# A change to a kernel

A Trainium2 kernel in raw Bass. Each change is traced through the code before it is run; then its result is given, and at the end why.

## The inputs

From the reference program:

~~~python
D_MODEL = 1024
BATCH = 1
SEQ = 256
DEPTH = 2
CHUNK = 64
HEAD_DIM = 64
SWA_HEADS = 8
SWA_KV_HEADS = 2
SWA_GROUP = SWA_HEADS // SWA_KV_HEADS
SWA_WINDOW = 128
SWA_WIN_CHUNKS = (SWA_WINDOW + CHUNK - 1) // CHUNK
RWKV_HEADS = 4
RWKV_W_RANK = 64
RWKV_A_RANK = 64
RWKV_G_RANK = 128
RWKV_GN_EPS = 64e-5
FOX_HEADS = 4
FOX_BLOCK = 128
DSA_HEADS = 4
IDX_HEADS = 4
IDX_DIM = 64
DSA_TOPK_MAX = 256
DSA_BLOCK = 128
D_FF = 2816
N_EXPERTS = 8
TOP_K = 2
D_FF_EXPERT = 1408
N_DENSE = (DEPTH + 1) // 2
N_MOE = DEPTH // 2
N_BRANCHES = 4
DN_ALPHA = (2 * DEPTH) ** 0.25
DN_BETA = (8 * DEPTH) ** -0.25
LN_EPS = 1e-5
ATTN_SCALE = HEAD_DIM ** -0.5
IDX_SCALE = IDX_DIM ** -0.5
IDX_W_SCALE = IDX_HEADS ** -0.5
SWA_Q = SWA_HEADS * HEAD_DIM
SWA_KV = SWA_KV_HEADS * HEAD_DIM
RWKV_W = RWKV_HEADS * HEAD_DIM
FOX_W = FOX_HEADS * HEAD_DIM
DSA_W = DSA_HEADS * HEAD_DIM
MIX_WIDTHS = (SWA_Q, RWKV_W, FOX_W, DSA_W)
MIX_WIDTH = SWA_Q + RWKV_W + FOX_W + DSA_W
D_IN = sum(IN_GROUPS)
def setup_inputs(seed=0):
    out = dict(first_inputs(seed))
    for name, value in second_inputs(seed + 1).items():
        if name != "x":
            out[name + "_2"] = value
    return out
def setup_inputs(seed=0):
    import zlib
    import numpy as np
    out = dict(_drawn_inputs(seed))
    spreads = {}
    factors = {'swa_sinks': 8.0,
     'rwkv_w_up': 8.0,
     'rwkv_a0': 7.995,
     'rwkv_k_k': 8.0,
     'rwkv_k_a': 3.975,
     'rwkv_gn_g': 4.98,
     'rwkv_gn_b': 7.933,
     'gate_bias': 3.769,
     'router_b': 4.769,
     'b_mod_2': 2.89,
     'norm_mix_2': 8.0,
     'moba_q_norm_2': 8.0,
     'moba_k_norm_2': 8.0,
     'moba_out_norm_2': 8.0,
     'diff_q_norm_2': 8.0,
     'diff_k_norm_2': 8.0,
     'diff_lambda_2': 4.545,
     'diff_subln_2': 8.0,
     'norm_ffn_2': 7.114}
    for name, (base, spread) in spreads.items():
        noise = np.random.default_rng([zlib.crc32(name.encode()), seed]).standard_normal(out[name].shape)
        drawn = base * np.exp(spread * noise) if base else spread * noise
        out[name] = __import__('jax').numpy.asarray(drawn.astype(out[name].dtype))
    for name, factor in factors.items():
        out[name] = (out[name] * factor).astype(out[name].dtype)
    return out
~~~

## The kernel

This version passes the check below. Parts that the changes do not touch are left out, as marked.

~~~python
from contextlib import ExitStack, contextmanager
import math
import numpy as np
import concourse.bass as bass
from concourse import mybir
F32 = mybir.dt.float32
U32 = mybir.dt.uint32
I32 = mybir.dt.int32
ALU = mybir.AluOpType
ACT = mybir.ActivationFunctionType
AX = mybir.AxisListType.X
P = 128
D = 1024
KT = D // P
SEQ = 256
NT = SEQ // P
DEPTH = 2
# ... lines 18 to 20 left out
FF = 1408
UNIT_FF = 256
FT = FF // P
# ... lines 24 to 29 stand in the diff
TWO_PI_B = float(np.floor((2 * math.pi - TWO_PI_A) * 2.0 ** 21) / 2.0 ** 21)
TWO_PI_C = 2 * math.pi - TWO_PI_A - TWO_PI_B
# ... lines 32 to 42 left out
SLOTS = 6
SLOT = 2048
UNIT = 256
MOD_HOME = {("ffn1", 0): 0, ("ffn2", 0): 1}
PACK = 3 * P
KEYS = [(0, P), (P, SEQ)]
MOD_UNITS = 6 * D // UNIT
# ... lines 50 to 52 left out
HEAD_GAINS = {"moba_q": "moba_q_norm_2", "moba_k": "moba_k_norm_2", "diff_q": "diff_q_norm_2",
# ... lines 54 to 57 left out
class Signals:
# ... lines 59 to 62 left out
        self.turn = None
    def sem(self, kind):
        if kind not in self.sems:
            self.sems[kind] = self.ctx.enter_context(self.nc.semaphore(kind))
        return self.sems[kind]
    def made(self, kind, *key, by=1):
        self.count[kind] = self.count.get(kind, 0) + by
        self.value[(kind, key)] = (self.count[kind], self.turn is not None)
        return self.sem(kind), by
    def also(self, kind, *key):
        self.value[(kind, key)] = (self.count[kind], self.turn is not None)
    def credit(self, kind):
        return self.known.per_turn[kind] if self.known and kind in CREDITED else 0
    def ready(self, kind, *key, back=0):
        value, looped = self.known.value[(kind, key)] if self.known else (1, False)
        if looped:
            step = self.known.per_turn[kind]
            return self.sem(kind), self.turn * step + (value + self.credit(kind) - back * step)
        return self.sem(kind), value
    @contextmanager
    def turns(self, eng, n, inner=None):
        before = dict(self.count)
        with eng.Fori(0, n) as turn:
            if inner is None:
                self.turn = turn
                yield turn
            else:
                with eng.Fori(0, inner) as place:
                    self.turn = turn * inner + place
                    yield place
        self.turn = None
        for kind, c in self.count.items():
            if c > before.get(kind, 0):
                self.per_turn[kind] = c - before.get(kind, 0)
def build(nc, a, out, known):
    with ExitStack() as ctx:
        S = Signals(nc, ctx, known)
        made, ready = S.made, S.ready
        def sb(name, shape, dt=F32):
            return ctx.enter_context(nc.sbuf_tensor(name, shape, dt))
        ring = sb("ring", [P, SLOTS, SLOT])
        x = sb("x", [P, NT, D])
        xT = sb("xT", [P, KT, SEQ])
        oT = sb("oT", [P, 10, SEQ])
# ... lines 107 to 111 left out
        router = sb("router", [P, KT, N_EXP])
# ... lines 113 to 115 left out
        ident = sb("ident", [P, P])
# ... lines 117 to 126 left out
        small = sb("small", [P, 256])
# ... lines 128 to 131 left out
        ARENA = 27700
        arena = sb("arena", [P, ARENA])
        psum = ctx.enter_context(nc.psum_tensor("psum", [P, 8, 512], F32))
        top = [0]
        def view(*shape, parts=P, at=None):
            n = int(np.prod(shape))
            o = top[0] if at is None else at
            if at is None:
                top[0] += n
            assert o + n <= ARENA, (o, n)
            v = arena[0:parts, o:o + n]
            names = "abcde"[:len(shape)]
            if len(shape) > 1:
                v = v.rearrange("p (%s) -> p %s" % (" ".join(names), " ".join(names)),
                                **{k: s for k, s in zip(names, shape)})
            return v
# ... lines 148 to 163 left out
        Wp, Wi, av, gv, sq, kp = [view(2, SEQ) for _ in range(6)]
# ... lines 165 to 175 left out
        top[0] = branch_end
# ... lines 177 to 183 left out
        top[0] = 0
        wb_last = view(5, D)
        prod = view(2, 2, 512)
        mergedT = view(KT, SEQ, at=10 * D)
# ... lines 188 to 202 stand in the diff
        logit = small[:, 32:48].rearrange("p (t e) -> p t e", t=NT)
        top8 = small[:, 48:64].rearrange("p (t e) -> p t e", t=NT)
# ... lines 205 to 211 stand in the diff
        m8 = small[:, 144:152]
        ss16, rt16, ri16 = [small[:, 152 + 16 * i:168 + 16 * i] for i in range(3)]
# ... lines 214 to 219 left out
        top[0] = 2560
# ... lines 221 to 235 left out
        top[0] = ARENA - 3 * SLOT - MOD_UNITS * UNIT
# ... lines 237 to 256 left out
        def kview(w):
            return w.rearrange("(k p) c -> p k c", p=P)
# ... lines 259 to 287 left out
        def dense_units(name, w1, w3, w2):
            for s in range(FFN_STEPS):
# ... lines 290 to 301 stand in the diff
        for l in range(DEPTH):
            segments += [("in2", l), ("out2", l), ("ffn2", l)]
# ... lines 304 to 307 left out
        def slot_of():
            n = [0]
            def take():
                n[0] += 1
                return (n[0] - 1) % SLOTS
            return take
        def barrier_of(eng):
            n = [0]
            def come():
                n[0] += 1
                eng.drain()
                eng.sem_inc(S.sem("phase_over"), 1)
                eng.wait_ge(S.sem("phase_over"), 4 * n[0])
            return come
        block = ctx.enter_context(nc.Block())
# ... lines 323 to 325 left out
        def _(sp):
            take = slot_of()
# ... lines 328 to 362 stand in the diff
                        load(unit, parts)
            for t in range(NT):
                sp.wait_ge(*ready("dve", "acc", "ffn2", DEPTH - 1, t))
                sp.dma_start(out[0, t * P:(t + 1) * P, :], x[:, t, :]).then_inc(S.sem("stored"), 16)
            sp.wait_ge(S.sem("stored"), 16 * NT)
        @block.gpsimd
        def _(pool):
            barrier = barrier_of(pool)
            def step(ins, *key):
                ins.then_inc(*made("pool", *key))
                pool.wait_ge(S.sem("pool"), S.count["pool"])
# ... lines 374 to 456 left out
            for kind in CREDITED:
                if known:
                    pool.sem_inc(S.sem(kind), known.per_turn[kind])
            for b in range(N_BARRIERS):
                barrier()
# ... lines 462 to 469 stand in the diff
                    turn_tables(0)
# ... lines 471 to 476 left out
        def _(act):
            barrier = barrier_of(act)
            def step(ins, *key):
                ins.then_inc(*made("act", *key))
            def two(v):
                return v.rearrange("p (a b) -> p a b", a=2)
            def dma(dst, src):
                act.dma_start(dst, src).then_inc(*made("param", by=16))
# ... lines 485 to 488 left out
            def keep_mod_rows(l):
                act.wait_ge(*ready("pe_job", "mod_rows", l, 0))
                step(act.copy(mod_rows[0:97, 0:4, :].rearrange("p c f -> p (c f)"),
                              psum[0:97, 2:4, :].rearrange("p b f -> p (b f)")), "mod_kept", l)
                act.wait_ge(*ready("pe_job", "mod_rows", l, 1))
                step(act.copy(mod_rows[0:97, 4:6, :].rearrange("p c f -> p (c f)"), psum[0:97, 1, :]), "mod_kept", l)
                act.wait_ge(*ready("act", "mod_kept", l))
                for g in range(4):
                    act.dma_start(mod_turned[12 * g:12 * g + 12, :], mod_rows[32 * g:32 * g + 1]
                                  .rearrange("o c (s f) -> o (c s) f", f=P)).then_inc(*made("mod_turned", l, by=16))
# ... lines 499 to 503 left out
            def dense(key):
                for s in range(FFN_STEPS):
                    act.wait_ge(*ready("pe_job", "h1", *key, s))
# ... lines 507 to 535 stand in the diff
                    gates_done[0] += 1
# ... lines 537 to 568 left out
            def turned(l, i):
# ... lines 570 to 605 left out
            for l in range(DEPTH):
# ... lines 607 to 700 left out
                if l == 0:
                    act.wait_ge(*ready("dve", "angles"))
# ... lines 703 to 709 stand in the diff
                    norm_root(1, "ln2", l)
# ... lines 711 to 713 left out
            def row_sum(which, l, t):
                act.wait_ge(*(ready("dve", "res", l, t) if which == "ffn" else ready("dve", "ln", "ln2", 1, t) if l == 0
# ... lines 716 to 792 left out
            for l in range(DEPTH):
# ... lines 794 to 879 left out
                warm_roots("ffn", l)
                row_sum("ffn", l, 0)
# ... lines 882 to 888 stand in the diff
            take = slot_of()
            def job(ins, *key):
                ins.then_inc(*made("pe_job", *key))
            def unit(*key):
                slot = take()
                pe.wait_ge(*ready("slot%d" % slot, "unit", *key))
# ... lines 895 to 897 left out
            def turn(src, tag, t, made_by=None):
# ... lines 899 to 958 left out
            def channel_tile(dst, w, c0, m, act_t=xT):
                for k in range(KT):
                    ins = pe.matmul(dst, w[:, k * 256 + c0:k * 256 + c0 + m], act_t[:, k, :],
                                    start=(k == 0), stop=(k == KT - 1))
                return ins
# ... lines 964 to 983 left out
            def first_step(key, hand_over):
                wt = [unit(key, w, 0) for w in ("w1", "w3")]
# ... lines 986 to 996 left out
            def dense(key, hand_over):
                first_step(key, hand_over)
                w2 = unit(key, "w2", 0)
                for s in range(1, FFN_STEPS):
                    for i, (w, what, eng) in enumerate((("w1", "silu", "act"), ("w3", "g", "dve"))):
# ... lines 1002 to 1004 left out
                        wt = unit(key, w, s)
# ... lines 1006 to 1009 left out
                    if s < FFN_STEPS - 1:
                        down(key, s - 1, w2)
                        w2 = unit(key, "w2", s)
# ... lines 1013 to 1017 left out
                down(key, last, w2_last, (0,))
                if key in MOD_HOME:
# ... lines 1020 to 1035 stand in the diff
                pe.matmul(psum[:, 5, 0:8], before[:], assigned[:, 0, :], start=True, stop=True)
                pe.matmul(psum[:, 5, 8:16], ones[:], assigned[:, 0, :], start=True, stop=False)
                pe.matmul(psum[:, 5, 8:16], before[:], assigned[:, 1, :], start=False, stop=True)
# ... lines 1039 to 1097 stand in the diff
                    for k2 in range(4):
# ... lines 1099 to 1588 left out
        def _(dve):
            barrier = barrier_of(dve)
            def step(ins, *key):
                ins.then_inc(*made("dve", *key))
                dve.wait_ge(S.sem("dve"), S.count["dve"])
            def xstep(ins, *key):
                ins.then_inc(*made("x_dve", *key))
                value = S.count["x_dve"] + S.credit("x_dve")
                dve.wait_ge(S.sem("x_dve"), S.turn * (known.per_turn["x_dve"] if known else 1) + value)
            def free(ins, *key):
                ins.then_inc(*made("dve", *key))
            def two(v):
                return v.rearrange("p (a b) -> p a b", a=2)
# ... lines 1602 to 1633 left out
            def dense(key):
# ... lines 1635 to 1645 left out
            def add_dense(seg, l, t):
                key = (seg, l)
                dve.wait_ge(*(ready("pe_job", "sum", *key) if t == 0 else ready("pe_job", "down", *key, FFN_STEPS - 1)))
                for h in range(2):
                    xh = x[:, t, h * 512:h * 512 + 512]
                    ys = psum[:, 4 + 2 * t + h, :]
                    if seg == "ffn1":
                        step(dve.scalar_tensor_tensor(out=xh, in0=xh, scalar=ALPHA, in1=ys, op0=ALU.mult,
                                                      op1=ALU.add), "acc", *key, t)
                    else:
# ... lines 1656 to 1673 stand in the diff
                                       .broadcast_to([P, NT, 2, N_EXP]),
                                       idxf[:, :, 0:2].unsqueeze(3).broadcast_to([P, NT, 2, N_EXP]), ALU.is_equal))
                step(dve.tensor_tensor(assigned[:], onehot[:, :, 0, :], onehot[:, :, 1, :], ALU.add), "assigned")
                dve.wait_ge(*ready("pe_job", "ranks"))
# ... lines 1678 to 1713 stand in the diff
                    step(dve.tensor_scalar(ang[:, 1, t * 8:t * 8 + 8], invf[:], ang[:, 0, t:t + 1], None, ALU.mult))
                for dst, quarter in ((1, 0.0), (2, 0.25)):
                    src = ang[:, 1, :] if dst == 1 else ang[:, 0, :]
                    if dst == 1:
                        step(dve.tensor_copy(ang[:, 0, :], ang[:, 1, :]))
                        src = ang[:, 0, :]
# ... lines 1720 to 1851 left out
            for l in range(DEPTH):
# ... lines 1853 to 1976 left out
                for qt, (k0, nk) in enumerate(KEYS):
# ... lines 1978 to 1989 left out
                    for rnd in range(TOPK // 8):
                        step(dve.max(m8, src))
                        step(dve.match_replace(picked[:, rnd % 2, 0:nk], m8, src, TAKEN))
                        src = picked[:, rnd % 2, 0:nk]
# ... lines 1994 to 2018 left out
                if l == 1:
                    for t in range(NT):
                        step(dve.tensor_scalar(acc[:, t, :], x[:, t, :], ALPHA, None, ALU.mult))
                    dve.wait_ge(*ready("pe_job", "router"))
# ... lines 2023 to 2030 left out
                    dve.wait_ge(*ready("act", "router_exp"))
# ... lines 2032 to 2038 stand in the diff
                    dve.wait_ge(*ready("rows", "ln2", 0))
# ... lines 2040 to 2169 left out
    _, known = program(arrays, None, bacc)
    nc, _ = program(arrays, known, bacc)
    r = run(nc, [arrays], core_ids=[0])
    return r.results[0]["out_0"]
~~~

## The check

Each version is built for the chip and then run in the instruction-level simulator with its race detector on. The run must end, and the outputs must be finite and agree with the reference within bounds. A version can fail by a data race, a semaphore race, a deadlock, NaN or inf, wrong values, a read of memory that it has not written, or a refusal by the build. The simulator fills memory that was never written with NaN and refuses most reads of bytes that still belong to an earlier tile.

## Change 1, to the kernel above

~~~diff
--- before.py
+++ after.py
@@ -24,6 +24,14 @@
 STEPS = (FT + 1) // 2
 FFN_STEPS = 2 * FF // UNIT_FF
 N_EXP = 8
+ROOM = 96
+GRP = 32
+SETS, SET = 2, 4
+GROUPS = SET * ROOM // GRP
+WIDE = SET * ROOM
+X_SLOTS, AHEAD = 11, 6
+BEFORE_MOE = DEPTH * (13 + 16 + 4) + 3 * FFN_STEPS
+BLOCKS = (FT + 1) // 2
 IN_SWA, IN_RWKV, IN_FOX, IN_DSA, IN_GATE = 0, 768, 1792, 2564, 3272
 TOPK = 64
 TWO_PI_A = 6.28125
@@ -188,15 +196,23 @@
         top[0] = 0
         sil = view(2, 512)
         gT = view(3, 512)
-        xgT, yb = view(KT, P), view(D)
-        gather, scatter, scatterT = view(NT, P), view(NT, P), view(NT, P)
-        acc = view(NT, D)
-        number, before = view(P), view(P)
-        number_i = view(P).bitcast(I32)
+        top[0] = 0
+        xgT, yb = view(KT, WIDE), view(2, 3, 512)
+        number, before = view(WIDE), view(P)
         onehot, ranked, assigned = view(NT, 2, N_EXP), view(NT, 2, N_EXP), view(NT, N_EXP)
-        rank, over, turn_of, slot1, found, found_slot, found_wt = [view(NT, 2) for _ in range(7)]
-        most, slot_now, wt_now, rounds = view(2), view(NT), view(NT), view(2)
-        rounds_i = view(2).bitcast(I32)
+        rank, over, code = [view(NT, 2) for _ in range(3)]
+        most, rounds, rounds_i = view(2), view(2), view(2).bitcast(I32)
+        xsil, other = view(3, 256), view(WIDE)
+        assert top[0] <= 8192
+        top[0] = 8192 + 672
+        hT, hx, acc, scatterT = view(FT, WIDE), view(2, 3, 256), view(NT, D), view(3, SEQ)
+        assert top[0] <= ARENA - 3 * SLOT - MOD_UNITS * UNIT + NT * D
+        top[0] = ARENA - 3 * SLOT - MOD_UNITS * UNIT + 2 * NT * D
+        x_slots = [view(SLOT) for _ in range(X_SLOTS - SLOTS - 2)]
+        gather, scatter = view(NT, WIDE), view(NT, WIDE)
+        number_i = scatter[:, 0, :].bitcast(I32)
+        x_slots = ([ring[:, (i + BEFORE_MOE) % SLOTS, :] for i in range(SLOTS)] + [oT[:, 0:8, :].rearrange("p a b -> p (a b)"),
+                                                            xT[:].rearrange("p a b -> p (a b)")] + x_slots)
         stat = small[:, 0:24].rearrange("p (t h s) -> p t h s", t=NT, h=2)
         mv = small[:, 24:28].rearrange("p (t s) -> p t s", t=NT)
         sd, rs = small[:, 28:30], small[:, 30:32]
@@ -205,7 +221,7 @@
         idx8 = small[:, 64:80].rearrange("p (t e) -> p t e", t=NT)
         idxf = small[:, 80:96].rearrange("p (t e) -> p t e", t=NT)
         wts = small[:, 96:100].rearrange("p (t e) -> p t e", t=NT)
-        e2, turn_no = small[:, 100:102], small[:, 102:103]
+        e2 = small[:, 100:102]
         comb, picks = small[:, 104:106], small[:, 106:110].rearrange("p (t e) -> p t e", t=NT)
         mx, nm, den, es, rc = [small[:, 208 + 8 * i:216 + 8 * i].rearrange("p (b q h) -> p b q h", b=2, q=NT)
                                for i in range(5)]
@@ -290,12 +306,29 @@
                 yield (name, "w1", s), [(0, UNIT_FF, kview(w1)[:, :, s * UNIT_FF:(s + 1) * UNIT_FF])]
                 yield (name, "w3", s), [(0, UNIT_FF, kview(w3)[:, :, s * UNIT_FF:(s + 1) * UNIT_FF])]
                 yield (name, "w2", s), [(None, D, kview(w2)[:, 2 * s:2 * s + 2, :])]
-        def ffn_units(name, w1, w3, w2):
-            for s in range(STEPS):
-                n = min(2, FT - 2 * s)
-                yield (name, "w1", s), [(0, n * P, kview(w1)[:, :, s * 256:s * 256 + n * P])]
-                yield (name, "w3", s), [(0, n * P, kview(w3)[:, :, s * 256:s * 256 + n * P])]
-                yield (name, "w2", s), [(None, D, kview(w2)[:, 2 * s:2 * s + n, :])]
+        def expert_units():
+            ks = [a[n][0].rearrange("e (k p) c -> p e k c", p=P) for n in ("exp_w1", "exp_w3")]
+            fs = a["exp_w2"][0].rearrange("e (f p) d -> p e f d", p=P)
+            for q in range(SETS):
+                es_ = slice(SET * q, SET * q + SET)
+                for c in range(BLOCKS - 1):
+                    for w, src in zip(("w1", "w3"), ks):
+                        for kp in range(KT // 2):
+                            yield (w, q, c, kp), [(2, 0, 256, src[:, es_, 2 * kp:2 * kp + 2, 256 * c:256 * c + 256])]
+                for kp in range(KT // 2):
+                    yield ("w13", q, kp), [(2, P * i, P, src[:, es_, 2 * kp:2 * kp + 2, FF - P:FF])
+                                           for i, src in enumerate(ks)]
+                for d in range(2):
+                    for j in range(FT):
+                        yield ("w2", q, d, j), [(1, 0, 512, fs[:, es_, j, 512 * d:512 * d + 512])]
+        x_units = list(expert_units())
+        x_place = {key: u for u, (key, _) in enumerate(x_units)}
+        assert len(x_units) % X_SLOTS == 0
+        def x_dmas(u):
+            return SET * len(x_units[u][1])
+        def x_landed(u, turn):
+            mine = range(u % X_SLOTS, len(x_units), X_SLOTS)
+            return turn * (16 * sum(x_dmas(v) for v in mine)) + 16 * sum(x_dmas(v) for v in mine if v <= u)
         segments = []
         for l in range(DEPTH):
             segments += [("in", l), ("gate", l), ("out", l), ("ffn1", l) if l == 0 else ("moe", l)]
@@ -328,35 +361,48 @@
             order = []
             for t in range(NT):
                 sp.dma_start(x[:, t, :], a["x"][0, t * P:(t + 1) * P, :]).then_inc(*made("x_in%d" % t, by=16))
-            def load(unit, parts, loop=""):
+            def load(unit, parts):
                 slot = take()
                 if len(order) >= SLOTS:
-                    old, old_back = order[-SLOTS]
-                    sp.wait_ge(*ready("x_pe" if loop else "pe_job", "unit", *old, back=old_back))
+                    sp.wait_ge(*ready("pe_job", "unit", *order[-SLOTS][0]))
                 for c0, n, src in parts:
                     k = src.shape[1]
                     if c0 is None:
                         dst = ring[:, slot, 0:k * D].rearrange("p (k c) -> p k c", k=k)
                     else:
                         dst = ring[:, slot, :].rearrange("p (k c) -> p k c", k=KT)[:, :, c0:c0 + n]
-                    inc = made(loop + "slot%d" % slot, "unit", *unit, by=16)
-                    sp.dma_start(dst, src).then_inc(*inc)
+                    sp.dma_start(dst, src).then_inc(*made("slot%d" % slot, "unit", *unit, by=16))
                 order.append((unit, 0))
             for seg, l in segments:
                 if seg in ("ffn1", "ffn2"):
                     for unit, parts in dense_units((seg, l), *dense_weights(seg, l)):
                         load(unit, parts)
                 elif seg == "moe":
-                    sp.wait_ge(*ready("pe_job", "unit", *order[-1][0]))
+                    def load_expert_unit(u):
+                        slot = x_slots[u % X_SLOTS]
+                        for n, c0, w, src in x_units[u][1]:
+                            dst = slot.rearrange("p (e k c) -> p e k c", e=SET, k=n)
+                            for x_ in range(SET):
+                                sp.dma_start(dst[:, x_, :, c0:c0 + w] if n > 1 else dst[:, x_, 0, c0:c0 + w],
+                                             src[:, x_]).then_inc(S.sem("x_slot%d" % (u % X_SLOTS)), 16)
+                    assert len(order) == BEFORE_MOE
+                    for u in range(AHEAD):
+                        sp.wait_ge(*ready("pe_job", "unit", *order[u - SLOTS][0]))
+                        load_expert_unit(u)
                     sp.wait_ge(*ready("dve", "rounds"))
-                    n_rounds = sp.value_load(rounds_i[0:1, 0:1], min_val=1, max_val=2)
-                    with S.turns(sp, n_rounds, N_EXP) as e:
-                        here = list(ffn_units(("moe", l), a["exp_w1"][0, e], a["exp_w3"][0, e], a["exp_w2"][0, e]))
-                        del order[:]
-                        order.extend([(unit, 1) for unit, _ in here[-SLOTS:]])
-                        for unit, parts in here:
-                            load(unit, parts, "x_")
+                    sp.wait_ge(*ready("pe_job", "router"))
+                    n_rounds = sp.value_load(rounds_i[0:1, 0:1], min_val=1, max_val=3)
+                    n = len(x_units)
+                    with S.turns(sp, n_rounds):
+                        for u in range(AHEAD, n + AHEAD):
+                            if u >= X_SLOTS:
+                                sp.wait_ge(*ready("x_pe", "unit", *x_units[u - X_SLOTS][0]))
+                            else:
+                                sp.wait_ge(*ready("x_pe", "unit", *x_units[u - X_SLOTS + n][0], back=1))
+                            load_expert_unit(u % n)
                     sp.wait_ge(*ready("pe_job", "spread", 0, 0))
+                    for u in range(AHEAD):
+                        sp.wait_ge(S.sem("x_slot%d" % u), x_landed(u, n_rounds))
                     del order[:]
                 else:
                     for unit, parts in unit_list((seg, l)):
@@ -462,8 +508,8 @@
                 if b == BARRIERS_1 - 1:
                     fetch_modulation(0)
                 if b == 2 * BARRIERS_1 - 1:
-                    step(pool.iota(number_i[:], [[1, P]], base=0, channel_multiplier=0))
-                    step(pool.tensor_copy(number[:], number_i[:]))
+                    step(pool.iota(number_i, [[1, WIDE]], base=0, channel_multiplier=0))
+                    step(pool.tensor_copy(number[:], number_i))
                     step(pool.memset(before[:], 1.0))
                     pool.affine_select(out=before[:], in_=before[:], compare_op=ALU.is_ge, fill=0.0, base=-1,
                                        pattern=[[1, P]], channel_multiplier=-1).then_inc(*made("pool", "numbers"))
@@ -507,29 +553,60 @@
                     if s >= 2:
                         act.wait_ge(*ready("dve", "g", *key, s - 2))
                     step(act.activation(sil[:, s % 2, :], psum[:, (2 * s) % 4, :], ACT.Silu), "silu", *key, s)
-            def ffn(seg, l):
-                if seg == "moe":
-                    act.wait_ge(*ready("pe_job", "gather0"))
-                    step(act.copy(xgT[:].rearrange("p (b k) c -> p b (k c)", b=2), psum[:, 6:8, :]), "xg0")
-                    act.wait_ge(*ready("dve", "rounds"))
-                    n_turns = act.value_load(rounds_i[0:1, 1:2], min_val=N_EXP, max_val=2 * N_EXP)
-                    with S.turns(act, n_turns):
-                        for s in range(STEPS):
-                            n = P * min(2, FT - 2 * s)
-                            act.wait_ge(*ready("x_pe", "h1", s))
-                            act.wait_ge(*ready("x_dve", "g", (s - 2) % STEPS, back=0 if s >= 2 else 1))
-                            act.activation(sil[:, s % 2, 0:n], psum[:, (2 * s) % 4, 0:n], ACT.Silu)\
-                                .then_inc(*made("x_act", "silu", s))
-                        act.wait_ge(*ready("x_pe", "down", STEPS - 1))
-                        act.copy(yb[:].rearrange("p (b c) -> p b c", b=2), psum[:, 4:6, :])\
-                            .then_inc(*made("x_act", "yb"))
-                        act.wait_ge(*ready("x_pe", "gather"))
-                        act.copy(xgT[:].rearrange("p (b k) c -> p b (k c)", b=2), psum[:, 6:8, :])\
-                            .then_inc(*made("x_act", "xg"))
-                else:
-                    dense((seg, l))
-                    if (seg, l) in MOD_HOME:
-                        keep_mod_rows(MOD_HOME[(seg, l)])
+            def experts():
+                act.wait_ge(*ready("dve", "rounds"))
+                n_rounds = act.value_load(rounds_i[0:1, 0:1], min_val=1, max_val=3)
+                def xstep(ins, *key):
+                    ins.then_inc(*made("x_act", *key))
+                def keep_tokens(q):
+                    for k in range(0, KT, 2):
+                        act.wait_ge(*ready("x_pe", "gather", q, k))
+                        xstep(act.copy(xgT[:, k, :], psum[:, 6, 0:WIDE]), "xg", q, k)
+                def gate_block(q, c):
+                    n = 256 if c < BLOCKS - 1 else P
+                    act.wait_ge(*ready("x_pe", "h3", q, c))
+                    if c > 0 or q > 0:
+                        act.wait_ge(*ready("x_dve", "g", *((q, c - 1) if c > 0 else (q - 1, BLOCKS - 1))))
+                    else:
+                        act.wait_ge(*ready("x_dve", "g", SETS - 1, BLOCKS - 1, back=1))
+                    xstep(act.activation(xsil[:, :, 0:n], psum[:, 3 * (c % 2):3 * (c % 2) + 3, 0:n], ACT.Silu),
+                          "silu", q, c)
+                def keep_block(q, c):
+                    n = min(2, FT - 2 * c)
+                    act.wait_ge(*ready("x_pe", "turned", q, c))
+                    xstep(act.copy(hT[:, 2 * c:2 * c + n, :], psum[:, 6:6 + n, 0:WIDE]), "hT", q, c)
+                def keep_scatter(q):
+                    act.wait_ge(*ready("x_pe", "scatterT", q))
+                    xstep(act.copy(scatterT[:, 0:2, :], psum[:, 6, :].rearrange("p (a b) -> p a b", a=2)),
+                          "scatterT", q)
+                    xstep(act.copy(scatterT[:, 2, :], psum[:, 7, 0:SEQ]), "scatterT", q)
+                def keep_rows_of(q, d):
+                    act.wait_ge(*ready("x_pe", "y", q, d))
+                    xstep(act.copy(yb[:, d], psum[:, 3 * d:3 * d + 3, :]), "y", q, d)
+                with S.turns(act, n_rounds):
+                    keep_tokens(0)
+                    for q in range(SETS):
+                        gate_block(q, 0)
+                        gate_block(q, 1)
+                        keep_block(q, 0)
+                        gate_block(q, 2)
+                        keep_block(q, 1)
+                        gate_block(q, 3)
+                        keep_block(q, 2)
+                        keep_scatter(q)
+                        gate_block(q, 4)
+                        keep_block(q, 3)
+                        keep_block(q, 4)
+                        gate_block(q, 5)
+                        keep_block(q, 5)
+                        if q + 1 < SETS:
+                            keep_tokens(q + 1)
+                        keep_rows_of(q, 0)
+                        keep_rows_of(q, 1)
+            def feed_forward(seg, l):
+                dense((seg, l))
+                if (seg, l) in MOD_HOME:
+                    keep_mod_rows(MOD_HOME[(seg, l)])
             def gates(l, n, banks):
                 for _ in range(n):
                     j = gates_done[0] % 16
@@ -703,7 +780,10 @@
                     for side, sign in ((0, -1.0), (1, 1.0)):
                         step(act.activation(trig_sin[:, :, side, :], two(ang[:, 1, :]), ACT.Sin, scale=sign))
                     step(act.activation(trig_cos[:], two(ang[:, 2, :]), ACT.Sin), "trig")
-                ffn("ffn1" if l == 0 else "moe", l)
+                if l == 0:
+                    feed_forward("ffn1", 0)
+                else:
+                    experts()
                 if l == 0:
                     warm_roots("ln2", l)
                     norm_root(0, "ln2", l)
@@ -882,7 +962,7 @@
                 modulate("ffn", l, 0)
                 row_sum("ffn", l, 1)
                 modulate("ffn", l, 1)
-                ffn("ffn2", l)
+                feed_forward("ffn2", l)
         @block.tensor
         def _(pe):
             barrier = barrier_of(pe)
@@ -1020,16 +1100,6 @@
                     add_mod(MOD_HOME[key], 1)
                 down(key, last - 1, w2, (1,))
                 down(key, last, w2_last, (1,))
-            def gather_tokens():
-                for k in range(KT):
-                    for t in range(NT):
-                        ins = pe.matmul(psum[:, 6 + k // 4, (k % 4) * P:(k % 4) * P + P], x[:, t, k * P:k * P + P],
-                                        gather[:, t, :], start=(t == 0), stop=(t == NT - 1))
-                return ins
-            def turn_scatter():
-                for t in range(NT):
-                    ins = pe.transpose(psum[:, 4, t * P:t * P + P], scatter[:, t, :], ident[:])
-                return ins
             def experts():
                 pe.wait_ge(*ready("pool", "numbers"))
                 pe.wait_ge(*ready("dve", "assigned"))
@@ -1039,59 +1109,137 @@
                 pe.matmul(psum[:, 5, 16:24], ones[:], assigned[:, 0, :], start=True, stop=False)
                 job(pe.matmul(psum[:, 5, 16:24], ones[:], assigned[:, 1, :], start=False, stop=True), "ranks")
                 pe.wait_ge(*ready("dve", "rounds"))
-                pe.wait_ge(*ready("dve", "matrices0"))
-                job(gather_tokens(), "gather0")
-                job(turn_scatter(), "turned0")
-                pe.wait_ge(*ready("act", "xg0"))
-                pe.wait_ge(*ready("dve", "scatterT0"))
-                n_turns = pe.value_load(rounds_i[0:1, 1:2], min_val=N_EXP, max_val=2 * N_EXP)
+                n_rounds = pe.value_load(rounds_i[0:1, 0:1], min_val=1, max_val=3)
                 def xjob(ins, *key):
                     ins.then_inc(*made("x_pe", *key))
                 def xunit(*key):
-                    slot = take()
-                    pe.wait_ge(*ready("x_slot%d" % slot, "unit", *key))
-                    return ring[:, slot, :]
-                def down(s, w2):
-                    n = min(2, FT - 2 * s)
-                    pe.wait_ge(*ready("x_dve", "g", s))
+                    u = x_place[key]
+                    pe.wait_ge(S.sem("x_slot%d" % (u % X_SLOTS)), x_landed(u, S.turn))
+                    return x_slots[u % X_SLOTS]
+                held = {}
+                def free_bank(b, *key, after=None):
+                    kind, old, back = held.get(b, ("x_dve", ("acc", SETS - 1, 1, b - 6), 1))
+                    if kind != after:
+                        pe.wait_ge(*ready(kind, *old, back=back))
+                    held[b] = key[0], key[1:], 0
+                def gather_tokens(q, k):
+                    if k == 0:
+                        pe.wait_ge(*ready("x_dve", "gather", q))
+                    free_bank(6 + k % 2, ("x_act", "x_dve")[k % 2], "xg", q, k, after="x_dve" if k == 0 else None)
+                    for t in range(NT):
+                        ins = pe.matmul(psum[:, 6 + k % 2, 0:WIDE], x[:, t, k * P:k * P + P], gather[:, t, :],
+                                        start=(t == 0), stop=(t == NT - 1))
+                    xjob(ins, "gather", q, k)
+                def spread_unit(key, k0, o, n):
+                    slot = xunit(*key)
+                    for k2 in range(2):
+                        k = k0 + k2
+                        for g in range(GROUPS):
+                            w0 = (2 * (g * GRP // ROOM) + k2) * 256
+                            ins = pe.matmul(psum[GRP * (g % 4):GRP * (g % 4) + GRP, o[0] + g // 4, o[1]:o[1] + n],
+                                            xgT[:, k, GRP * g:GRP * g + GRP], slot[:, w0:w0 + n],
+                                            start=(k == 0), stop=(k == KT - 1))
+                    return ins
+                def block(q, c, w):
+                    for kp in range(KT // 2):
+                        if w == "w1" and kp == 0 and c >= 2:
+                            pe.wait_ge(*ready("x_dve", "g", q, c - 2))
+                        ins = spread_unit((w, q, c, kp), 2 * kp, (3 * (c % 2), 256 * (w == "w3")), 256)
+                        xjob(ins, "unit", w, q, c, kp)
+                    S.also("x_pe", "h1" if w == "w1" else "h3", q, c)
+                def last_block(q):
+                    c = BLOCKS - 1
+                    for kp in range(KT // 2):
+                        if kp == 0:
+                            pe.wait_ge(*ready("x_dve", "g", q, c - 2))
+                        ins = spread_unit(("w13", q, kp), 2 * kp, (3 * (c % 2), 0), 256)
+                        xjob(ins, "unit", "w13", q, kp)
+                        if kp == 1:
+                            turn_block(q, c - 1)
+                    S.also("x_pe", "h1", q, c)
+                    S.also("x_pe", "h3", q, c)
+                def turn_block(q, c):
+                    n = min(2, FT - 2 * c)
+                    pe.wait_ge(*ready("x_dve", "g", q, c))
                     for f in range(n):
-                        for h in range(2):
-                            ins = pe.matmul(psum[:, 4 + h, :], gT[:, s % 3, f * P:f * P + P],
-                                            w2[:, f * D + h * 512:f * D + h * 512 + 512],
-                                            start=(s == 0 and f == 0), stop=(s == STEPS - 1 and f == n - 1))
-                    xjob(ins, "down", s)
-                    S.also("x_pe", "unit", ("moe", 1), "w2", s)
-                with S.turns(pe, n_turns):
-                    pe.wait_ge(*ready("x_act", "xg", back=1))
-                    w2 = None
-                    for s in range(STEPS):
-                        n = min(2, FT - 2 * s)
-                        for i, (w, what, eng) in enumerate((("w1", "silu", "x_act"), ("w3", "g", "x_dve"))):
-                            b = (2 * s + i) % 4
-                            if s < 2:
-                                pe.wait_ge(*ready("x_dve", "acc", s, back=1))
-                            else:
-                                pe.wait_ge(*ready(eng, what, s - 2))
-                            wt = xunit(("moe", 1), w, s)
-                            for f in range(n):
-                                ins = channel_tile(psum[:, b, f * P:f * P + P], wt, f * P, P, xgT)
-                            xjob(ins, "h1" if i == 0 else "h3", s)
-                            S.also("x_pe", "unit", ("moe", 1), w, s)
-                        if s == 1:
-                            pe.wait_ge(*ready("x_act", "yb", back=1))
-                        if s >= 1:
-                            down(s - 1, w2)
-                        w2 = xunit(("moe", 1), "w2", s)
-                    down(STEPS - 1, w2)
-                    pe.wait_ge(*ready("x_dve", "matrices"))
-                    xjob(gather_tokens(), "gather")
-                    pe.wait_ge(*ready("x_act", "yb"))
-                    for t in range(NT):
-                        for h in range(2):
-                            ins = pe.matmul(psum[:, 2 * t + h, :], scatterT[:, t, :], yb[:, h * 512:h * 512 + 512],
-                                            start=True, stop=True)
-                        xjob(ins, "scattered", t)
-                    xjob(turn_scatter(), "turned")
+                        free_bank(6 + f, "x_act", "hT", q, c, after="x_dve")
+                        for r in range(3):
+                            ins = pe.transpose(psum[:, 6 + f, r * P:r * P + P], hx[:, c % 2, r, f * P:f * P + P],
+                                               ident[:])
+                    xjob(ins, "turned", q, c)
+                def turn_scatter(q):
+                    pe.wait_ge(*ready("x_dve", "scatter", q))
+                    for r in range(3):
+                        if r != 1:
+                            free_bank(6 + r // 2, "x_act", "scatterT", q)
+                        for t in range(NT):
+                            o = (r % 2) * 256 + t * P
+                            ins = pe.transpose(psum[:, 6 + r // 2, o:o + P], scatter[:, t, r * P:r * P + P], ident[:])
+                    xjob(ins, "scatterT", q)
+                def down_unit(q, d, j):
+                    if j == 0 and d == 0:
+                        pe.wait_ge(*ready("x_dve", "g", q, BLOCKS - 2))
+                    elif j == 0:
+                        pe.wait_ge(*ready("x_dve", "g", q, BLOCKS - 1))
+                    if j % 2 == 0 and d == 0:
+                        pe.wait_ge(*ready("x_act", "hT", q, j // 2))
+                    slot = xunit("w2", q, d, j)
+                    for g in range(GROUPS):
+                        w0 = (g * GRP // ROOM) * 512
+                        ins = pe.matmul(psum[GRP * (g % 4):GRP * (g % 4) + GRP, 3 * d + g // 4, :],
+                                        hT[:, j, GRP * g:GRP * g + GRP], slot[:, w0:w0 + 512],
+                                        start=(j == 0), stop=(j == FT - 1))
+                    xjob(ins, "unit", "w2", q, d, j)
+                    if j == FT - 1:
+                        S.also("x_pe", "y", q, d)
+                def scatter_rows(q, d, t):
+                    if t == 0:
+                        pe.wait_ge(*ready("x_act", "y", q, d))
+                    free_bank(6 + t, "x_dve", "acc", q, d, t, after="x_act")
+                    for r in range(3):
+                        ins = pe.matmul(psum[:, 6 + t, :], scatterT[:, r, t * P:t * P + P], yb[:, d, r, :],
+                                        start=(r == 0), stop=(r == 2))
+                    xjob(ins, "scattered", q, d, t)
+                with S.turns(pe, n_rounds):
+                    for k in range(KT):
+                        gather_tokens(0, k)
+                    pe.wait_ge(*ready("x_act", "xg", 0, KT - 2))
+                    pe.wait_ge(*ready("x_dve", "xg", 0, KT - 1))
+                    for q in range(SETS):
+                        block(q, 0, "w1")
+                        if q > 0:
+                            scatter_rows(q - 1, 1, 0)
+                            scatter_rows(q - 1, 1, 1)
+                        block(q, 0, "w3")
+                        block(q, 1, "w1")
+                        turn_block(q, 0)
+                        block(q, 1, "w3")
+                        block(q, 2, "w1")
+                        turn_block(q, 1)
+                        block(q, 2, "w3")
+                        block(q, 3, "w1")
+                        turn_block(q, 2)
+                        block(q, 3, "w3")
+                        turn_scatter(q)
+                        block(q, 4, "w1")
+                        turn_block(q, 3)
+                        block(q, 4, "w3")
+                        last_block(q)
+                        for j in range(FT):
+                            down_unit(q, 0, j)
+                            if j == 2:
+                                turn_block(q, BLOCKS - 1)
+                            elif j > 2 and q + 1 < SETS:
+                                gather_tokens(q + 1, j - 3)
+                        for j in range(FT):
+                            down_unit(q, 1, j)
+                            if j in (2, 4):
+                                scatter_rows(q, 0, j // 2 - 1)
+                        if q + 1 < SETS:
+                            pe.wait_ge(*ready("x_act", "xg", q + 1, KT - 2))
+                            pe.wait_ge(*ready("x_dve", "xg", q + 1, KT - 1))
+                    scatter_rows(SETS - 1, 1, 0)
+                    scatter_rows(SETS - 1, 1, 1)
             def out_rows(kind, l, src):
                 ws = []
                 for t in range(NT):
@@ -1656,18 +1804,6 @@
                         gs = xs[:, t, h * 512:h * 512 + 512]
                         step(dve.tensor_tensor(gs, ys, grow[:, 1, h * 512:h * 512 + 512], ALU.mult))
                         step(dve.tensor_tensor(xh, gs, xh, ALU.add), "acc", *key, t)
-            def matrices(do):
-                do(dve.tensor_scalar(found[:], turn_of[:], turn_no, None, ALU.is_equal))
-                do(dve.tensor_tensor(found_slot[:], found[:], slot1[:], ALU.mult))
-                do(dve.tensor_reduce(slot_now[:], found_slot[:], AX, ALU.add))
-                do(dve.tensor_tensor(found_wt[:], found[:], wts, ALU.mult))
-                do(dve.tensor_reduce(wt_now[:], found_wt[:], AX, ALU.add))
-                do(dve.tensor_scalar(slot_now[:], slot_now[:], -1.0, None, ALU.add))
-                do(dve.tensor_scalar(turn_no, turn_no, 1.0, None, ALU.add))
-                for t in range(NT):
-                    do(dve.tensor_scalar(gather[:, t, :], number[:], slot_now[:, t:t + 1], None, ALU.is_equal))
-                    do(dve.tensor_scalar(scatter[:, t, :], number[:], slot_now[:, t:t + 1], wt_now[:, t:t + 1],
-                                         ALU.is_equal, ALU.mult), "matrices" if do is xstep else "matrices0")
             def experts():
                 dve.wait_ge(*ready("pool", "numbers"))
                 step(dve.tensor_tensor(onehot[:], number[:, 0:N_EXP].unsqueeze(1).unsqueeze(1)
@@ -1678,36 +1814,77 @@
                 for c in range(2):
                     step(dve.tensor_tensor(ranked[:, :, c, :], onehot[:, :, c, :],
                                            psum[:, 5, 0:16].rearrange("p (t e) -> p t e", t=NT), ALU.mult))
+                step(dve.tensor_reduce(most[:, 0:1], psum[:, 5, 16:24], AX, ALU.max))
+                step(dve.tensor_scalar(rounds[:, 0:1], most[:, 0:1], float(ROOM), 1.0, ALU.is_gt, ALU.add))
+                step(dve.tensor_scalar(rounds[:, 1:2], most[:, 0:1], float(2 * ROOM), None, ALU.is_gt))
+                step(dve.tensor_tensor(rounds[:, 0:1], rounds[:, 0:1], rounds[:, 1:2], ALU.add))
+                step(dve.tensor_copy(rounds_i[:], rounds[:]), "rounds")
                 step(dve.tensor_reduce(rank[:], ranked[:], AX, ALU.add))
-                step(dve.tensor_scalar(over[:], rank[:], float(P), None, ALU.is_ge))
-                step(dve.scalar_tensor_tensor(out=turn_of[:], in0=over[:], scalar=float(N_EXP), in1=idxf[:, :, 0:2],
+                step(dve.tensor_scalar(over[:], rank[:], float(ROOM), None, ALU.is_ge))
+                step(dve.tensor_scalar(code[:], rank[:], float(2 * ROOM), None, ALU.is_ge))
+                step(dve.tensor_tensor(over[:], over[:], code[:], ALU.add))
+                step(dve.scalar_tensor_tensor(out=code[:], in0=over[:], scalar=float((N_EXP - 1) * ROOM), in1=rank[:],
                                               op0=ALU.mult, op1=ALU.add))
-                step(dve.scalar_tensor_tensor(out=slot1[:], in0=over[:], scalar=-float(P), in1=rank[:],
+                step(dve.scalar_tensor_tensor(out=code[:], in0=idxf[:, :, 0:2], scalar=float(ROOM), in1=code[:],
                                               op0=ALU.mult, op1=ALU.add))
-                step(dve.tensor_scalar(slot1[:], slot1[:], 1.0, None, ALU.add))
-                step(dve.tensor_reduce(most[:, 0:1], psum[:, 5, 16:24], AX, ALU.max))
-                step(dve.tensor_scalar(rounds[:, 0:1], most[:, 0:1], float(P), 1.0, ALU.is_gt, ALU.add))
-                step(dve.tensor_scalar(rounds[:, 1:2], rounds[:, 0:1], float(N_EXP), None, ALU.mult))
-                step(dve.tensor_copy(rounds_i[:], rounds[:]), "rounds")
-                matrices(step)
-                dve.wait_ge(*ready("pe_job", "turned0"))
-                step(dve.tensor_copy(scatterT[:], two(psum[:, 4, 0:SEQ])), "scatterT0")
-                n_turns = dve.value_load(rounds_i[0:1, 1:2], min_val=N_EXP, max_val=2 * N_EXP)
-                with S.turns(dve, n_turns):
-                    matrices(xstep)
-                    for s in range(STEPS):
-                        n = P * min(2, FT - 2 * s)
-                        dve.wait_ge(*ready("x_act", "silu", s))
-                        dve.wait_ge(*ready("x_pe", "h3", s))
-                        dve.tensor_tensor(gT[:, s % 3, 0:n], sil[:, s % 2, 0:n], psum[:, (2 * s + 1) % 4, 0:n],
-                                          ALU.mult).then_inc(*made("x_dve", "g", s))
+                n_rounds = dve.value_load(rounds_i[0:1, 0:1], min_val=1, max_val=3)
+                def pick_tokens(q):
+                    if q > 0:
+                        dve.wait_ge(*ready("x_pe", "gather", q - 1, KT - 1))
                     for t in range(NT):
-                        dve.wait_ge(*ready("x_pe", "scattered", t))
-                        for h in range(2):
-                            part_of = acc[:, t, h * 512:h * 512 + 512]
-                            xstep(dve.tensor_tensor(part_of, part_of, psum[:, 2 * t + h, :], ALU.add), "acc", t)
-                    dve.wait_ge(*ready("x_pe", "turned"))
-                    xstep(dve.tensor_copy(scatterT[:], two(psum[:, 4, 0:SEQ])), "scatterT")
+                        xstep(dve.tensor_scalar(gather[:, t, :], number[:], code[:, t, 0:1], None, ALU.is_equal))
+                        xstep(dve.tensor_scalar(other[:], number[:], code[:, t, 1:2], None, ALU.is_equal))
+                        xstep(dve.tensor_tensor(gather[:, t, :], gather[:, t, :], other[:], ALU.add), "gather", q)
+                def weigh_tokens(q):
+                    if q > 0:
+                        dve.wait_ge(*ready("x_pe", "scatterT", q - 1))
+                    for t in range(NT):
+                        xstep(dve.tensor_scalar(scatter[:, t, :], number[:], code[:, t, 0:1], wts[:, t, 0:1],
+                                                ALU.is_equal, ALU.mult))
+                        xstep(dve.tensor_scalar(other[:], number[:], code[:, t, 1:2], wts[:, t, 1:2],
+                                                ALU.is_equal, ALU.mult))
+                        xstep(dve.tensor_tensor(scatter[:, t, :], scatter[:, t, :], other[:], ALU.add), "scatter", q)
+                    xstep(dve.tensor_scalar(code[:], code[:], -float(WIDE), None, ALU.add))
+                def keep_tokens(q):
+                    for k in range(1, KT, 2):
+                        dve.wait_ge(*ready("x_pe", "gather", q, k))
+                        dve.tensor_copy(xgT[:, k, :], psum[:, 7, 0:WIDE]).then_inc(*made("x_dve", "xg", q, k))
+                def gate_block(q, c):
+                    n, o = (256, 256) if c < BLOCKS - 1 else (P, P)
+                    dve.wait_ge(*ready("x_act", "silu", q, c))
+                    dve.wait_ge(*ready("x_pe", "h3", q, c))
+                    if c >= 2:
+                        dve.wait_ge(*ready("x_pe", "turned", q, c - 2))
+                    dve.tensor_tensor(hx[:, c % 2, :, 0:n], xsil[:, :, 0:n],
+                                      psum[:, 3 * (c % 2):3 * (c % 2) + 3, o:o + n], ALU.mult)\
+                        .then_inc(*made("x_dve", "g", q, c))
+                def add_rows(q, d):
+                    for t in range(NT):
+                        dve.wait_ge(*ready("x_pe", "scattered", q, d, t))
+                        part_of = acc[:, t, d * 512:d * 512 + 512]
+                        dve.tensor_tensor(part_of, part_of, psum[:, 6 + t, :], ALU.add)\
+                            .then_inc(*made("x_dve", "acc", q, d, t))
+                with S.turns(dve, n_rounds):
+                    pick_tokens(0)
+                    keep_tokens(0)
+                    weigh_tokens(0)
+                    for q in range(SETS):
+                        if q > 0:
+                            add_rows(q - 1, 1)
+                        gate_block(q, 0)
+                        gate_block(q, 1)
+                        if q + 1 < SETS:
+                            pick_tokens(q + 1)
+                        gate_block(q, 2)
+                        gate_block(q, 3)
+                        gate_block(q, 4)
+                        gate_block(q, 5)
+                        if q + 1 < SETS:
+                            weigh_tokens(q + 1)
+                            keep_tokens(q + 1)
+                        add_rows(q, 0)
+                    add_rows(SETS - 1, 1)
+                    dve.wait_ge(*ready("x_dve", "acc", SETS - 1, 1, 1))
             def angles():
                 step(dve.tensor_copy(ang[:, 0, 0:NT], pos[:]))
                 for t in range(NT):
@@ -2032,7 +2209,6 @@
                     step(dve.tensor_scalar(wts[:, :, 0], e2, 1.0, None, ALU.add))
                     step(dve.reciprocal(wts[:, :, 0], wts[:, :, 0]))
                     step(dve.tensor_tensor(wts[:, :, 1], wts[:, :, 0], e2, ALU.mult))
-                    step(dve.memset(turn_no, 0.0))
                 if l == 0:
                     angles()
                     dense(("ffn1", 0))
~~~

### Trace

1. Hunks in order.
- Constants: ROOM 96, WIDE 384, 11 x_slots, AHEAD 6, BEFORE_MOE.
- Arena views re-laid; `number_i` aliases `scatter`; x_slots reuse ring, `oT`, `xT` and three arena slots.
- `turn_no` goes.
- `expert_units`, `x_dmas`, `x_landed` replace `ffn_units`.
- SP prefetches 6 units, then loops over rounds on x_slot0..10.
- Pool's iota is widened to 384.
- ACT `experts` (banks 0-7, x_act); `feed_forward` split out.
- PE `experts`: 32-column groups, banks 0-5 for products, 6-7 for gathers, transposes and scatters.
- DVE `matrices` removed; `code` and a new loop added.
- The `turn_no` memset is removed.

2. Space. The first group holds 3072+3072+384+128+32+32+16+12+6+768+384 = 7906, at most 8192. The second starts at 8864: +4224+1536+2048+768 = 17440 against 15412+2048 = 17460. The third starts at 19508: +6144+768+768 = 27188, under 27700. All the printed asserts hold.

3. Units. Per set there are 5·2·4 = 40, plus 4 "w13", plus 22 "w2" = 66. Two sets give 132 = 12·11, so the modulus assert holds. BEFORE_MOE = 2·33+33 = 99, the l=0 and l=1 mixer units plus ffn1; the two `for l` segment loops are separate, so this agrees. Ring slot (u+99)%6 is the slot of `order[u-6]`, which is what SP waits on.

4. DMA shapes. A "w1" unit views the slot as e=4, k=2, c=256; `src[:, x_]` is [P,2,256]. "w13" puts 128 columns at 0 and at 128. "w2" has k=1, c=512. PE offsets: g=0 gives 0, g=3 gives expert 1 at 512, g=11 gives expert 3 at 1536, +256 for k2=1. The down product uses (g//3)·512. They match.

5. Can a slot be overwritten early? At u=6 in turn 0 SP waits on unit 127 with back=1, which the credit meets; `oT` is then written, and `xT` at u=7. The preceding `ready("pe_job", "router")` holds these until the router's reads of `xT` are done. At u=11 it waits for unit 0 of this turn. At u=137 it waits for unit 126 and refills slot 5 with unit 5. PE waits `x_landed(u, S.turn)`: for unit 0 in turn 1 this is the full turn total plus 16·8, exactly u=132's load. All DMAs of a unit must land, and the next unit on that semaphore starts only after PE consumed the last. After the loop SP waits for the six surplus loads, and neither SP nor PE called `take` in between, so their counters agree. CREDITED is in omitted lines.

6. PSUM groups. `spread_unit` writes quadrant g%4 of bank o+g//4, twelve separate bank × quadrant groups. The w1 accumulation finishes before w3's start in columns 256:512. Per the Trainium skill's PSUM page a start clears bits but not data, so w1's sums stay. Down groups stay open over j while gathers start groups only in banks 6-7. Output starts are 0/32/64/96, which are legal.

7. Banks 0-5 reuse. Block c=2 waits g(q,0), and g itself follows silu, so both readers are finished. The c=5 block waits g(q,3); down d=0 waits g(q,4), d=1 waits g(q,5). Does block(q+1,0,"w1") have no wait? `scatter_rows(q, 0, 0)` earlier on PE waited for y(q,0), the ACT read of banks 0-2. Block(q+1,1) follows the wait for y(q,1). Across turns the two final scatters supply the same waits. On first entry all bank-5 DVE reads precede "rounds".

8. Banks 6-7 by `free_bank`. First k=0: the skipped wait is covered by x_dve "gather", later than the last acc in DVE order. k=1 waits acc(1,1,1) back=1. k=2 waits ACT xg(0,0). turn_block(0,0) waits ACT for bank 6; bank 7's DVE read precedes g(0,0). turn_scatter waits hT(q,2). gather(q+1,0) waits hT(q,5), gather(q+1,1) waits hT(q,4). scatter(q,0,0) skips an ACT holder, but y(q,0) follows `keep_tokens(q + 1)` on ACT. scatter(q,0,1) waits DVE xg(1,7) when q=0. The body ends with acc(1,1,t), which is the default `held` value. No open pair is left.

9. Is there a cycle among engines? PE block 1 w1, transpose 0 (needs g0), w3, then ACT silu1 and hT0; transpose 1 needs hT0, which is available. Transpose 3 waits scatterT, which ACT copies before gate 4. Transpose 4 inside `last_block` needs g4 and hT3, both independent of block 5. At j=2 transpose 5 needs g5, which needs only block 5 and transposes that PE has already issued. For the middle set change DVE picks after g1, then weighs, keeps odd gathers, then adds rows; PE emits them in that order. The last scatter waits y(1,1), and ACT is free. No cycle.

10. SBUF reuse. `xsil` waits the previous g. `hx` waits turned(q,c-2); for c=0,1 of the next set add_rows(q-1,1) stands after turned(q-1,5). `scatterT`, `yb` and `hT` are rewritten only after a later PE job than their last reader. `gather` q=1 waits gather(0,7). `scatter` q=1 waits scatterT(0). xsteps wait on themselves, so `other` and `code` are safe.

11. Arithmetic. Rank 100, expert 5: over=1, code = 672+100+480 = 1252. Turn 1 set 1 has subtracted 3·384 = 1152, leaving 100: expert 5 is place 1 of set 1, so 96+4 = 100. Right. Rank 200 gives over=2 and 1544+96e. At most 256 tokens gives 3 rounds, in line with `max_val=3`. `code` is decremented after weighing and before the next pick.

12. Operands. DVE products take one PSUM input and one SBUF input. Pool's iota, copy and select touch only SBUF. `number_i` is consumed before "numbers", which DVE awaits before writing `scatter`.

13. Does Pool's early writing hit live data? `number` is now at 6144..6528 and `before` at 6528..6656, inside `prod` at 5120..7168; before the change they were at 7424 and up. Pool writes after barrier 2·BARRIERS_1-1. Whether `prod` is still in use then stands in omitted lines. The same holds for the tenants of 19508..27188 and for the modulation results. The printed layout leaves 8192..8864 and 17460..19508 free on purpose, but no printed line settles `prod`.

14. Weighing: every printed loop closes in waits, banks, counts and arithmetic. The riskiest printed access is the unwaited block(q+1,0,"w1") into banks 0-2, closed by `pe.wait_ge(*ready("x_act", "y", q, d))` in `scatter_rows`. The remaining doubt is a data race of Pool's `number` with `prod`, which the printed lines do not show. The forecast is a pass, with a race as the next most likely result.

Verdict before the run: it passes the check (chance of passing: 69 in 100).

### Result

The version passed the check. It also gave the right result on a Trainium2 chip.

## Why change 1 passed

A near version failed with a data race:

~~~text
PsumBankConflict: PSUM bank conflict (core 0): Activation READ(psum) and the earlier PE WRITE(psum) both use PSUM bank 0, partitions 0-31, and nothing orders them: the earlier instruction is PE instruction #3193 and engine Activation is only synchronized with PE instructions through #3180.
Prior Instruction I-6958 :  PE Matmult out=[dt.float32@psum_set+256:[[4096, 32], [1, 256]]] in=[dt.float32@ring_set+2304:[[12288, 128], [1, 256]], dt.float32@arena_set+384:[[27700, 128], [1, 32]]] start_tensor_calc=False stop_tensor_calc=False tile_size=(128, 32) tile_position=(0, 0) 
[cut]
~~~

From that version to this one (the hunks that bear on the fault; 4 others are left out):

~~~diff
--- before.py
+++ after.py
@@ -565,5 +565,5 @@
                 def gate_block(q, c):
                     n = 256 if c < BLOCKS - 1 else P
-                    act.wait_ge(*ready("x_pe", "h1", q, c))
+                    act.wait_ge(*ready("x_pe", "h3", q, c))
                     if c > 0 or q > 0:
                         act.wait_ge(*ready("x_dve", "g", *((q, c - 1) if c > 0 else (q - 1, BLOCKS - 1))))
~~~

`block(q, c, "w1")` fills columns 0:256 of three banks, and `block(q, c, "w3")` then fills columns 256:512 of the same banks. ACT's Silu reads only the w1 half, so waiting for "h1" would cover the writes of its operands, yet PE would still be writing the bank being read. The line that prevents it is `act.wait_ge(*ready("x_pe", "h3", q, c))`.

The near version had "h1" there. Its message names a PE write at `psum_set+256`, bank 0, partitions 0-31, moving operand `ring_set+2304`, stationary `arena_set+384`. That is ring slot 1 plus 256 and `xgT` k=1, group 0. Unit 4, `("w3", 0, 0, 0)`, sits in slot (4+99)%6 = 1. Each k takes 12 matmuls, so k=1, g=0 is the 13th of the w3 block, and 3180+13 = 3193. #3180 is therefore the last w1 matmul, the one "h1" names. The printed text cuts off the ACT instruction; it is likely the Silu of q=0, c=0.

The deciding rule is in the message and in the Trainium skill's PSUM page: two engines must not touch one bank × quadrant at once, even at disjoint columns. The page says this raises `PSUM_COLLISION` and spoils reads. After "h3", PE's next block uses the other three banks, and `pe.wait_ge(*ready("x_dve", "g", q, c - 2))` protects the return to these.

The trace in hindsight. The outcome was right, but the near version's hazard was never examined. Steps 6 and 7 came closest: step 6 treated the shared bank only as an accumulation question, and step 7 checked reuse by later blocks, not Silu against the w3 half. Step 14 named a different access as the riskiest.

Step 5 is false: "the full turn total plus 16·8". Unit 0 is a "w1" unit with one part, so `x_dmas(0)` is 4·1 and the addend is 16·4 = 64; only "w13" units give 8.

Step 13 rested on left-out lines. The pass settles in the simulator its doubt about Pool's writes of `number` and `before` inside `prod`. Step 5's initial `back=1` waits also rely on the unprinted `CREDITED`, and the run shows they are met. The layout, unit-count and token-code sums recount correctly.

To carry over. When two products are packed into column halves of one PSUM bank × quadrant, check that a ScalarE or VectorE read of the first half waits for the last TensorE write of the second half, not merely for its own data, or that TensorE's writes of the second half wait for that read.
